# A change to a kernel

A Trainium2 kernel in Tile. Each change is traced through the code before it is run; then its result is given, and at the end why.

## The inputs

From the reference program:

~~~python
D_MODEL = 1024
BATCH = 1
SEQ = 512
DEPTH = 2
HEAD_DIM = 64
EPS = 1e-6
LRU_WIDTH = D_MODEL // 2
LRU_BLOCKS = 8
LRU_BLOCK = LRU_WIDTH // LRU_BLOCKS
LRU_CONV = 4
LRU_C = 8.0
SB_HEADS = 8
SB_WIDTH = SB_HEADS * HEAD_DIM
Q_BLOCK = 128
N_EVEN_SPLITS = 5
SWA_HEADS = D_MODEL // HEAD_DIM
SWA_KV_HEADS = 4
SWA_GROUP = SWA_HEADS // SWA_KV_HEADS
WINDOW = 128
D_FF = 2816
FFN_CONV = 3
N_EVEN = (DEPTH + 1) // 2
N_ODD = DEPTH // 2
N_MIXERS = 2
N_A = (DEPTH + 1) // 2
N_B = DEPTH // 2
N_SUB = 3
FFN_RES = 0.5
MLA_HEADS = 16
Q_LORA = 384
KV_LORA = 256
QK_NOPE = 64
QK_ROPE = 32
V_HEAD = 64
ROPE_THETA = 10000.0
DIL_GROUPS = ((128, 1), (512, 4), (2048, 16))
N_GROUPS = 3
DIL_HEADS = 16
DIL_HEAD_DIM = 64
DIL_BLOCK = 128
DIL_WIDTH = DIL_HEADS * DIL_HEAD_DIM
N_BUCKETS = 32
MAX_DISTANCE = 2048
_drawn_inputs = setup_inputs
def setup_inputs(seed=0):
    out = dict(first_inputs(seed))
    for name, value in second_inputs(seed + 1).items():
        if name != "x":
            out[name + "_2"] = value
    return out
def setup_inputs(seed=0):
    import zlib
    import numpy as np
    out = dict(_drawn_inputs(seed))
    spreads = {}
    factors = {'norm_mix_g': 8.0,
     'norm_ffn_g': 6.512,
     'ev_conv_b': 3.673,
     'ev_ba': 8.0,
     'ev_bx': 8.0,
     'ev_qn_g': 8.0,
     'ev_kn_g': 8.0,
     'od_qn_g': 8.0,
     'od_kn_g': 8.0,
     'od_sinks': 60.288,
     'ffn_conv_b': 8.0,
     'mla_q_norm_2': 64.0,
     'mla_kv_norm_2': 26.176,
     'norm_pre_2': 8.0,
     'norm_post_2': 8.0,
     'b_mod_2': 8.0,
     'ffn_w_gate_2': 3.416,
     'ffn_w_up_2': 3.176,
     'ffn_w_down_2': 3.186,
     'mla_w_in_2': 3.182,
     'mla_w_q_up_2': 3.504,
     'mla_w_kv_up_2': 3.199,
     'mla_w_o_2': 3.22,
     'dil_w_in_2': 3.238,
     'dil_w_o_2': 3.248,
     'rel_bias_2': 36.19}
    for name, (base, spread) in spreads.items():
        noise = np.random.default_rng([zlib.crc32(name.encode()), seed]).standard_normal(out[name].shape)
        drawn = base * np.exp(spread * noise) if base else spread * noise
        out[name] = __import__('jax').numpy.asarray(drawn.astype(out[name].dtype))
    for name, factor in factors.items():
        out[name] = (out[name] * factor).astype(out[name].dtype)
    return out
~~~

## The kernel

This version passes the check below. Parts that the changes do not touch are left out, as marked.

~~~python
from contextlib import ExitStack
import numpy as np
import concourse.bass as bass
import concourse.tile as tile
from concourse import mybir
F32 = mybir.dt.float32
F32R = mybir.dt.float32r
I32 = mybir.dt.int32
AF = mybir.ActivationFunctionType
ALU = mybir.AluOpType
PSUM = bass.MemoryType.PSUM
DRAM = bass.MemoryType.DRAM
SEQ, D, FF = 512, 1024, 2816
NB = D // 128
NFF = FF // 128
FF_PARTS = ((0, 6), (6, 4), (10, 6), (16, 6))
EPS = 1e-6
NEG = -1e30
ADA_LAG = 3
FIFTH_AFTER = 3
AHEAD = {2: 4, 8: 2}
SPREAD = {0: (4, 6)}
END_AFTER = dict(ffn=(0, 1, 2, 4), mixer=(0, 1, 2, 4, 5))
HALVES = (slice(0, 256), slice(256, 512))
FULL = slice(0, 512)
SLOTS = dict(h=16, y=9, o=12, v=8, t=12)
BANKS = dict(A=3, B=2, C=2, D=1)
NRAW = 3
NHL = 4
F1 = ("ffn_w_gate", "ffn_w_up", "ffn_w_down")
F2 = ("ffn_w_gate_2", "ffn_w_up_2", "ffn_w_down_2")
FIFTH = [(0, 4, 0, 128, "tt"), (4, 4, 0, 128, "tt"), (0, NB, 128, 128)]
LATER = [(0, NB, 0, 128), (0, 4, 128, 128, "tt"), (4, 4, 128, 128, "tt")]
WIDE = [(0, 4, 0, 256), (4, 4, 0, 256)]
HEAD_G = ("ev_qn_g", "ev_kn_g", "od_qn_g", "od_kn_g")
def tok_block(t):
    return lambda z: z[:, t * 128:(t + 1) * 128]
def tok_mod4(c):
    return lambda z: z.rearrange("p (m c) -> p c m", c=4)[:, c, :]
class Net:
    def __init__(self, ctx, tc, a):
        self.tc, self.nc, self.a = tc, tc.nc, a
        pool = lambda name, **k: ctx.enter_context(tc.tile_pool(name=name, bufs=1, **k))
        self.const, self.S, self.W, self.small = pool("const"), pool("s"), pool("w"), pool("small")
        self.psp = pool("psp", space=PSUM)
        self.dram = pool("dram", space=DRAM)
        self.queue, self.work = [], []
        self.n_dma = self.n_work = self.n_used = self.n_ring = 0
        self.raw, self.parts = {}, {}
        self.mod, self.gs, self.pg = {}, {}, {}
        self.flip = 0
        self.hold = True
        self.later_work = None
        self.last_silu = None
    def s(self, tag, name, dt=F32):
        return self.S.tile([128, 512], dt, tag=tag, name=name, bufs=SLOTS[tag])
    def s1(self, name, bufs, n=256):
        return self.S.tile([128, n], F32, tag=name, name=name, bufs=bufs)
    def tiny(self, tag, n, bufs=2, dt=F32):
        return self.small.tile([128, n], dt, tag=tag, name=tag, bufs=bufs)
    def ps(self, tag):
        return self.psp.tile([128, 512], F32, tag=tag, name="ps" + tag, bufs=BANKS[tag])
    def act(self, out, in_, func=AF.Copy, **k):
        return self.nc.scalar.activation(out=out, in_=in_, func=func, **k)
    def stt(self, out, in0, scalar, in1, op0=ALU.mult, op1=ALU.mult):
        self.nc.vector.scalar_tensor_tensor(out=out, in0=in0, scalar=scalar, in1=in1, op0=op0, op1=op1)
    def tt(self, out, in0, in1, op=ALU.mult, eng=None):
        (eng or self.nc.vector).tensor_tensor(out=out, in0=in0, in1=in1, op=op)
    def ts(self, out, in0, s1, s2=None, op0=ALU.mult, op1=None):
        k = {} if op1 is None else dict(op1=op1)
        self.nc.vector.tensor_scalar(out=out, in0=in0, scalar1=s1, scalar2=s2, op0=op0, **k)
    def copy(self, out, in_):
        self.nc.vector.tensor_copy(out=out, in_=in_)
    def mm(self, out, lhsT, rhs, start=True, stop=True, **k):
        self.nc.tensor.matmul(out=out, lhsT=lhsT, rhs=rhs, start=start, stop=stop, **k)
    def mm3(self, out, w, a, start, stop):
        self.mm(out, w[0], a[0], start, False)
        self.mm(out, w[0], a[1], False, False)
        self.mm(out, w[1], a[0], False, stop)
    def split(self, hi, lo, src):
        self.act(hi, src)
        self.tt(lo, src, hi, ALU.subtract)
    def hsplit(self, tag, src):
        hi, lo = self.s(tag, "hi", F32R), self.s(tag, "lo", F32R)
        self.split(hi, lo, src)
        return hi, lo
    def table(self, name, after=None):
        ins = self.nc.scalar.preload_act_table_set(name)
        self.after(ins, after)
        return ins
    def after(self, ins, prev):
        if prev is not None:
            self.tc.add_manual_dep(ins.ins, prev.ins.name, mybir.DependencyInfo(
                mybir.DependencyClass.NoSync, mybir.DependencyReason.DATA), reason="order")
    def plan_w(self, name, idx, k0, kt, c0, n, split=None, parts=None, use=True):
        ap = self.a[name]
        for i in idx:
            ap = ap[i]
        ap = ap.rearrange("(j p) n -> p j n", p=128)[:, k0:k0 + kt, c0:c0 + n]
        parts = parts or [(0, kt, c, 128) for c in range(0, n, 128)]
        self.queue.append(dict(ap=ap, kt=kt, n=n, split=split, parts=parts))
        i = len(self.queue) - 1
        if use:
            self.use(*[(i, p) for p in range(len(parts))])
        return i
    def use(self, *pieces):
        self.work += pieces
    def plan_vec(self, sub, vec):
        out = []
        src = self.ada_src[sub].rearrange("(j p) n -> p j n", p=128)
        for h in range(2):
            c0 = (self.ada_col[sub] + vec) * D + h * 512
            out += [dict(ap=src[:, 4 * m:4 * m + 4, c0:c0 + 512], kt=4, n=512, ada=(sub, vec, h, m)) for m in range(2)]
        return out
# ... lines 115 to 129 left out
    def _dma(self, i):
        c = self.queue[i]
        t = self.W.tile([128, 2048], F32, tag="raw", name="raw", bufs=NRAW)
        v = t[:, :c["kt"] * c["n"]].rearrange("p (k n) -> p k n", k=c["kt"])
        self.nc.sync.dma_start(out=v, in_=c["ap"])
        self.raw[i] = v
    def _piece(self, i, part):
        c = self.queue[i]
        raw = self.raw[i]
        if part is None:
            if "first" in c:
                self._first(raw, *c["first"])
# ... lines 142 to 144 left out
        if self.in_ring(i, part):
            hi = self.W.tile([128, 1024], F32R, tag="whi", name="whi", bufs=NHL)
            lo = self.W.tile([128, 1024], F32R, tag="wlo", name="wlo", bufs=NHL)
# ... lines 148 to 158 left out
    def in_ring(self, i, part):
        p = self.queue[i].get("parts")
        return part is not None and (self.queue[i]["split"] is not None or len(p[part]) == 4)
    def _ahead(self, n_hl=NHL):
        while self.n_work < len(self.work):
            i, part = self.work[self.n_work]
            ring = self.in_ring(i, part)
            slot = part is not None and not ring
            if ring and self.n_ring >= self.n_used + n_hl or part is not None and n_hl == 0 or slot and self.hold:
                break
            while self.n_dma < min(len(self.queue), i + NRAW):
# ... lines 170 to 175 left out
    def piece(self):
        key = self.order.pop(0)
        self.n_used += self.in_ring(*key)
        self._ahead()
        return self.parts.pop(key)
    def start(self):
        self.order = [w for w in self.work if w[1] is not None]
        self._ahead(0)
    def _ada(self, raw, sub, vec, h, m):
        self.ada_due(m == 0)
        sc = self.silu_c[0 if sub < 4 else 1]
        if m == 0:
            self.ada_acc = self.s1("ada", 1, 512)
        acc = self.ada_acc
        for k in range(4):
            i = 4 * m + k
            if i == 0:
                self.ts(acc, raw[:, 0, :], sc[:, :1])
            else:
                self.stt(acc, raw[:, k, :], sc[:, i:i + 1], acc, ALU.mult, ALU.add)
        if m:
            self.later_work = (self.n_work + ADA_LAG, lambda: self._ada_sum(acc, sub, vec, h))
    def ada_due(self, now=False):
        if self.later_work and (now or self.n_work >= self.later_work[0]):
            f, self.later_work = self.later_work[1], None
            f()
    def _ada_sum(self, acc, sub, vec, h):
        ps = self.ps("C")
        for g in range(4):
            self.mm(ps[32 * g:32 * g + 32, :128], self.ones[:, :32], acc[:, g * 128:(g + 1) * 128])
        row = self.small.tile([128, 128], F32, tag="adarow", name="adarow", bufs=1)
        self.copy(row, ps[:, :128])
        self.mm(ps[:, 128:256].rearrange("p (r g) -> p r g", g=4), row,
                self.ident.rearrange("p (g r) -> p r g", g=4))
        col = ps[:, 128:132]
        if sub not in self.mod:
# ... lines 212 to 218 left out
        if vec == 1:
            self.scaled_gain(sub)
        if vec == 2 and sub >= 4:
            g = self.tiny("pg", 8, bufs=3)
            c0 = self.colbase["norm_post_2"] + (sub - 4) * 8
            self.stt(g, md[:, 16:24], 1.0 if (sub - 4) % 3 == 1 else 0.5, self.cols[:, c0:c0 + 8])
            self.pg[sub] = g
    def plan_first(self, sub):
        src = self.ada_src[sub].rearrange("(j p) n -> p j n", p=128)
        c0 = self.ada_col[sub] * D
        for k in range(NB):
            ap = src[:, k, c0:c0 + 2 * D].rearrange("p (g n) -> p g n", g=4)
            self.queue.append(dict(ap=ap, kt=4, n=512, first=(sub, k)))
            self.work.append((len(self.queue) - 1, None))
    def _first(self, raw, sub, k):
        sc = self.silu_c[0 if sub < 4 else 1]
        if k == 0:
            self.first_sc = self.s("y", "first_sc").rearrange("p (k m) -> p k m", k=16)
            self.copy(self.first_sc[:, :8, :], sc.unsqueeze(2).to_broadcast([128, 8, 32]))
            self.first_ps = self.ps("D")
        ps = self.first_ps
# ... lines 240 to 243 left out
        row, out = self.s("y", "first_row"), self.ps("B")
        self.copy(row, ps)
        for i in range(4):
            sl = slice(i * 128, (i + 1) * 128)
            self.mm(out[:, sl].rearrange("p (r g) -> p r g", g=4), row[:, sl],
                    self.ident.rearrange("p (g r) -> p r g", g=4))
        md = self.mod[sub] = self.tiny("mod", 24, bufs=4)
        b0 = self.colbase["ada_b" if sub < 4 else "b_mod_2"] + self.ada_bias[sub]
# ... lines 252 to 254 left out
    def scaled_gain(self, sub):
        g = self.gs[sub] = self.tiny("gs", 8, bufs=3)
        self.stt(g, self.mod[sub][:, 8:16], 1.0, self.norm_g(sub), ALU.add, ALU.mult)
    def norm_g(self, sub):
        if sub < 4:
            c0 = self.colbase["norm_ffn_g" if sub % 2 else "norm_mix_g"] + sub // 2 * 8
        else:
            c0 = self.colbase["norm_pre_2"] + (sub - 4) * 8
        return self.cols[:, c0:c0 + 8]
    def col(self, name, i=0):
        c = self.colbase[name] + i
        return self.cols[:, c:c + 1]
    def cload(self, tag, name, n=512):
        t = self.s(tag, name)
        self.nc.scalar.dma_start(out=t[:, :n], in_=self.a[name])
        return t
    def setup(self):
        nc, a, cn = self.nc, self.a, self.const
        self.ident = cn.tile([128, 128], F32, name="ident")
# ... lines 274 to 281 left out
        self.cols = cn.tile([128, n], F32, name="cols")
        stage = [self.s("t", "stage") for _ in range((n + 127) // 128)]
        for k, (name, r) in enumerate(vecs):
# ... lines 285 to 296 left out
            if k == 1:
                nc.scalar.dma_start(out=self.ident, in_=a["k_ident"])
        for name in HEAD_G:
            i, o = divmod(self.colbase[name], 128)
            nc.gpsimd.dma_start(out=stage[i][o:o + 1, :128].rearrange("p (h d) -> p h d", h=2),
                                in_=a[name].unsqueeze(1).to_broadcast([1, 2, 64]))
        for name in ("blk2", "rev"):
            t = cn.tile([128, 128], F32, name=name)
            nc.gpsimd.dma_start(out=t, in_=a["k_" + name])
            setattr(self, name, t)
        self.ones = cn.tile([128, 128], F32, name="ones")
        nc.vector.memset(self.ones, 1.0)
        self.stage = stage
        self.columns(0)
        silu = cn.tile([128, 16], F32, name="silu_c")
        self.act(silu, self.cols[:, :16], AF.Silu)
        self.silu_c = [silu[:, :8], silu[:, 8:]]
        self.ada_src, self.ada_col, self.ada_bias = {}, {}, {}
        for sub in range(10):
            if sub < 4:
                self.ada_src[sub], self.ada_col[sub] = a["ada_w"][sub // 2], 3 * (sub % 2)
                self.ada_bias[sub] = sub * 24
            else:
                self.ada_src[sub], self.ada_col[sub] = a["w_mod_2"][(sub - 4) // 3], 3 * ((sub - 4) % 3)
                self.ada_bias[sub] = (sub - 4) * 24
    def columns(self, i):
        r = min(128, self.cols.shape[1] - 128 * i)
        ps = self.ps("C")
        self.nc.tensor.transpose(out=ps[:, :r], in_=self.stage[i][:r, :128], identity=self.ident[:r, :r])
        self.copy(self.cols[:, 128 * i:128 * i + r], ps[:, :r])
    def load_x(self):
        self.x = [self.const.tile([128, 512], F32, name=f"x{j}") for j in range(NB)]
        self.new_acc()
        for t in range(4):
            xin = [self.s("o", "xin"), self.s("o", "xin")]
            for g in range(2):
                self.nc.sync.dma_start(out=xin[g], in_=self.a["x"][0, t * 128:(t + 1) * 128, g * 512:(g + 1) * 512])
            for g in range(2):
                ps = self.ps("A")
                for i in range(4):
                    self.nc.tensor.transpose(out=ps[:, i * 128:(i + 1) * 128], in_=xin[g][:, i * 128:(i + 1) * 128],
                                             identity=self.ident)
                for i in range(4):
                    j = g * 4 + i
                    src, dst = ps[:, i * 128:(i + 1) * 128], self.x[j][:, t * 128:(t + 1) * 128]
                    if i % 2:
                        self.act(dst, src)
                    else:
                        self.copy(dst, src)
            if t % 2:
                for j in range(NB):
                    self.add_square(t // 2, self.x[j][:, HALVES[t // 2]])
    def store_x(self, half):
        for t in (2 * half, 2 * half + 1):
            for g in range(2):
                ps = self.ps("BC"[g])
                for i in range(4):
                    j = g * 4 + i
                    self.nc.tensor.transpose(out=ps[:, i * 128:(i + 1) * 128],
                                             in_=self.x[j][:, t * 128:(t + 1) * 128], identity=self.ident)
                o = self.s("t", "xout")
                if g:
                    self.act(o, ps)
                else:
                    self.copy(o, ps)
                self.nc.sync.dma_start(out=self.a["out"][0, t * 128:(t + 1) * 128, g * 512:(g + 1) * 512], in_=o)
    def new_acc(self):
        self.acc = [None, None]
    def add_square(self, half, src, bank=None):
        first = self.acc[half] is None
        if bank:
            sq = self.s1("sq", 3)
            self.act(sq, src, AF.Square)
            if first:
                self.acc[half] = self.ps(bank)
            self.sum_features(self.acc[half], sq, first)
        elif first:
            self.acc[half] = self.s1(f"acc{half}", 1)
            self.act(self.acc[half], src, AF.Square)
        else:
            sq = self.s1("sq", 3)
            self.act(sq, src, AF.Square)
            self.tt(self.acc[half], self.acc[half], sq, ALU.add)
    def sum_features(self, ps, sq, first):
        for t in range(2):
            sl = slice(t * 128, (t + 1) * 128)
            self.mm(ps[:, sl], sq[:, sl], self.ones, first and t == 0, True, skip_group_check=True)
    def rstd(self, acc, n=D):
        ps = acc
        if acc.shape[-1] == 256:
            ps = self.ps("C")
            self.sum_features(ps, acc, True)
        m, y, w = self.tiny("rm", 2), self.tiny("ry", 2), self.tiny("rw", 2)
        self.ts(m, ps[:, 0:256:128], 1.0 / n, EPS, ALU.mult, ALU.add)
        self.ts(y.bitcast(I32), m.bitcast(I32), 1, None, ALU.logical_shift_right)
        self.ts(y.bitcast(I32), y.bitcast(I32), -1, 0x5F3759DF, ALU.mult, ALU.add)
        for _ in range(3):
            self.stt(w, m, -0.5, y)
            self.tt(w, w, y)
            self.stt(y, w, 1.5, y, ALU.add, ALU.mult)
        for t in range(2):
            d = self.s1("diag", 2, 128)
            self.ts(d, self.ident, y[:, t:t + 1])
            self.mm(ps[:, 256 + t * 128:256 + (t + 1) * 128], self.ones, d, False, True, skip_group_check=True)
        return ps[:, 256:512]
    def modulate(self, sub, half, rb=None):
        if half == 0:
            self.h = ([self.s("h", f"hh{j}", F32R) for j in range(NB)], [self.s("h", f"hl{j}", F32R) for j in range(NB)])
        gs, md, sl = self.gs[sub], self.mod[sub], HALVES[half]
        rb = self.rstd(self.acc[half]) if rb is None else rb
        for j in range(NB):
            u = self.s1("u", 3)
            hh, hl = self.h[0][j][:, sl], self.h[1][j][:, sl]
            self.stt(u, self.x[j][:, sl], gs[:, j:j + 1], rb)
            self.act(hh, u, AF.Identity, bias=md[:, j:j + 1])
            self.stt(hl, u, md[:, j:j + 1], hh, ALU.add, ALU.subtract)
    def proj(self, out, w, acts, kts=range(NB), sl=FULL):
        for i, k in enumerate(kts):
            self.mm3(out[:, sl], (w[0][:, i, :], w[1][:, i, :]), (acts[0][k][:, sl], acts[1][k][:, sl]),
                     i == 0, i == len(kts) - 1)
    def proj_pieces(self, out, pieces, acts, sl):
        ks = [(k0 + i, w[0][:, i, :], w[1][:, i, :]) for k0, w in pieces for i in range(w[0].shape[1])]
        for n, (k, wh, wl) in enumerate(ks):
            self.mm3(out[:, sl], (wh, wl), (acts[0][k][:, sl], acts[1][k][:, sl]), n == 0, n == len(ks) - 1)
    def fifth(self):
        return [(0, self.piece()), (4, self.piece())]
    def proj_halves(self, outs, acts):
        ws = [self.fifth() if i == 4 else [(0, self.piece())] for i in range(len(outs))]
        for sl in HALVES:
            for out, w in zip(outs, ws):
                self.proj_pieces(out, w, acts, sl)
    def proj_next(self, tag, acts, kts=range(NB)):
        w = self.piece()
        ps = self.ps(tag)
        self.proj(ps, w, acts, kts)
        return ps
    def value_half(self, p, ws, acts, tb, tag, ptag):
        kts = [(k0 + i, w[0][:, i, :], w[1][:, i, :]) for k0, w in ws for i in range(w[0].shape[1])]
        ps = self.ps(ptag)
        for i in range(2):
            cut = tb(2 * p + i)
            o = ps[:, i * 256:(i + 1) * 256]
            for n, (k, wh, wl) in enumerate(kts):
                h, l = cut(acts[0][k]), cut(acts[1][k])
                self.mm(o, h, wh, n == 0, False)
                self.mm(o, h, wl, False, False)
# ... lines 443 to 446 left out
    def values_from(self, ws, acts, tb=tok_block, tag="v", ptag="A"):
        return [v for p in range(2) for v in self.value_half(p, ws, acts, tb, tag, ptag)]
    def values(self, acts, tb=tok_block, tag="v", ptag="A"):
        w0 = self.piece()
        w1 = self.piece()
        return self.values_from([(0, w0), (4, w1)], acts, tb, tag, ptag)
    def pair_and_values(self, acts, then=None):
# ... lines 454 to 457 left out
        for p, sl in enumerate(HALVES):
            for i in range(2):
                self.proj(outs[i], w[i], acts, sl=sl)
            if p and then:
                then(outs[0])
            v += self.value_half(p, [(0, w[2]), (4, w[3])], acts, tok_block, "v", "B")
            if p and then:
                then(outs[1])
            self.proj_pieces(outs[2], w5, acts, sl)
        return outs, v
    def plan_out(self, name, idx, k0, kt):
        for c in range(4):
            self.plan_w(name, idx, k0, kt, c * 256, 256)
    def plan_wide(self, name, idx, k0, kt):
        n = 1024 // kt
        for c in range(0, D, n):
            self.plan_w(name, idx, k0, kt, c, n, parts=[(0, kt, 0, n)])
    def plan_last(self, name, idx, k0, kt, tags=["vt"] * NB):
        if kt in (4, NB):
            self.plan_wide(name, idx, k0, 4)
            k0 += 4
        if kt == 4:
            return
        for c in range(4):
            self.plan_w(name, idx, k0, 4, c * 256, 256,
                        parts=[(0, 4, i * 128, 128, tags[2 * c + i]) for i in range(2)])
        if kt < NB:
            self.plan_wide(name, idx, k0 + 4, kt - 4)
    def plan_mixer_out(self, sub, name):
        k0 = AHEAD.get(sub, 0)
        if k0:
            self.plan_wide(name, (0,), 0, k0)
        self.plan_last(name, (0,), k0, NB - k0, ["tt"] * 4 + ["to"] * 4)
    def wide_pieces(self, kt):
        m = NB // kt
        for q in range(kt):
            w = self.piece()
            for i in range(m):
                sl = slice(i * 128, (i + 1) * 128)
                yield w[0][:, :, sl], w[1][:, :, sl]
    def last_pieces(self, kt):
        out = [[] for _ in range(NB)]
        if kt in (4, NB):
            for o, w in zip(out, self.wide_pieces(4)):
                o.append((0, w))
        if kt == 4:
            return out
        for o in out:
            o.append((4 if kt == NB else 0, self.piece()))
        if kt < NB:
            for o, w in zip(out, self.wide_pieces(kt - 4)):
                o.append((4, w))
        return out
    def out_part(self, sub, acts, kts, mode, nxt=None, ws=None):
        if mode in ("first", "mid"):
            for j, w in enumerate(ws or (self.piece() for _ in range(NB))):
                ps = self.ps("A")
                self.proj(ps, w, acts, kts)
                self.finish_block(sub, j, ps, FULL, mode)
            return
        self.ada_due(True)
        self.new_acc()
        ws = self.last_pieces(len(kts))
        self.hold = True
        ends = [self.end_half(sub, half, nxt) for half in range(2)]
        for half in range(2):
            sl = HALVES[half]
            for j in range(NB):
                ps = self.ps("A")
                ks = [(k0 + i, w[0][:, i, :], w[1][:, i, :]) for k0, w in ws[j] for i in range(w[0].shape[1])]
                for n, (i, wh, wl) in enumerate(ks):
                    k = kts[i]
                    self.mm3(ps[:, sl], (wh, wl), (acts[0][k][:, sl], acts[1][k][:, sl]), n == 0, n == len(ks) - 1)
                self.finish_block(sub, j, ps, sl, mode)
                if half and j in END_AFTER["mixer" if mode == "only" else "ffn"]:
                    next(ends[0], None)
                if half and j == FIFTH_AFTER:
                    self.hold = False
                    self._ahead()
                    self.hold = True
        for end in ends:
            for _ in end:
                pass
    def finish_block(self, sub, j, ps, sl, mode):
        last = mode in ("last", "only")
        if sub < 4:
            x = self.x[j][:, sl]
            self.stt(x, ps[:, sl], self.mod[sub][:, 16 + j:17 + j], x, ALU.mult, ALU.add)
            if last:
                self.add_square(sl.start // 256, x)
            return
        y = self.y[j][:, sl]
        if mode in ("first", "only"):
            self.act(y, ps[:, sl])
        else:
            self.tt(y, ps[:, sl], y, ALU.add)
        if last:
            self.add_square(sl.start // 256, y)
    def end_half(self, sub, half, nxt):
        sl = HALVES[half]
        if sub >= 4:
            rb = self.rstd(self.acc[half])
            self.acc[half] = None
            yield
            for j in range(NB):
                u = self.s1("u", 3)
                x = self.x[j][:, sl]
                self.stt(u, self.y[j][:, sl], self.pg[sub][:, j:j + 1], rb)
                self.tt(x, x, u, ALU.add, self.nc.gpsimd if j % 2 else None)
                if nxt is not None:
                    self.add_square(half, x, "C")
                if j == 3:
                    yield
            yield
        if nxt is None:
            self.store_x(half)
            return
        rb = self.rstd(self.acc[half])
        yield
        self.modulate(nxt, half, rb)
    def out_splits(self, sub, o):
        for t in o:
            k = len(self.outs[0])
            tags = "hh" if k < AHEAD.get(sub, 0) else "vy"
            hi, lo = (self.s(tag, n, F32R) for tag, n in zip(tags, ("hi", "lo")))
            self.split(hi, lo, t)
            self.outs[0].append(hi)
            self.outs[1].append(lo)
    def mixer_out_first(self, sub, o):
        self.outs = ([], [])
        if sub >= 4:
            self.y = [self.s("o", f"y{j}") for j in range(NB)]
        n = AHEAD.get(sub, 0)
        if n:
            self.out_splits(sub, o[:n])
            self.out_part(sub, self.outs, range(n), "first", ws=self.wide_pieces(n))
    def mixer_out(self, sub, o, nxt):
        n = AHEAD.get(sub, 0)
        self.out_splits(sub, o[n:])
        self.hold = False
        self.out_part(sub, self.outs, range(n, NB), "last" if n else "only", nxt=nxt)
    def plan_ffn(self, names, idx):
        for k0, kt in FF_PARTS:
            for c in range(k0, k0 + kt, 2):
                parts = FIFTH if c == 2 else None
                g = self.plan_w(names[0], idx, 0, NB, c * 128, 256, parts=parts, use=False)
                u = self.plan_w(names[1], idx, 0, NB, c * 128, 256, use=False)
                if c == 2:
                    self.use((g, 0), (g, 1), (u, 0), (g, 2), (u, 1))
                else:
                    self.use((g, 0), (u, 0), (g, 1), (u, 1))
            (self.plan_last if k0 + kt == NFF else self.plan_out)(names[2], idx, k0, kt)
    def ffn(self, sub, nxt, conv=None):
        self.hold = False
        if sub >= 4:
            self.y = [self.s("y", f"y{j}") for j in range(NB)]
        for k0, kt in FF_PARTS:
            hid = ([], [])
            for b in range(k0, k0 + kt):
# ... lines 617 to 625 left out
                s = self.s("t", "act")
                if conv is None:
                    self.last_silu = self.act(s, psg, AF.Silu)
                else:
                    cw = lambda t: self.col("ffn_conv_w", conv * 66 + t * NFF + b)
                    self.act(s, psg, AF.Identity, scale=cw(2), bias=self.col("ffn_conv_b", conv * NFF + b))
                    self.stt(s[:, 1:], psg[:, :511], cw(1), s[:, 1:], ALU.mult, ALU.add)
                    self.stt(s[:, 2:], psg[:, :510], cw(0), s[:, 2:], ALU.mult, ALU.add)
                    self.last_silu = self.act(s, s, AF.Silu)
                self.tt(s, s, psu)
                hi, lo = self.hsplit("o", s)
                hid[0].append(hi)
                hid[1].append(lo)
            self.out_part(sub, hid, range(kt), "first" if k0 == 0 else "last" if k0 + kt == NFF else "mid", nxt=nxt)
    def rsqrt(self, m, y, w, ss, n):
        self.ts(m, ss, 1.0 / n, EPS, ALU.mult, ALU.add)
        self.act(y, m, AF.Ln)
        self.act(y, y, AF.Exp, scale=-0.5)
        self.stt(w, m, -0.5, y)
        self.tt(w, w, y)
        self.stt(y, w, 1.5, y, ALU.add, ALU.mult)
    def head_rstd(self, ps):
        sq = self.s("t", "hsq")
        self.act(sq, ps, AF.Square)
        ss = self.ps("C")
        self.mm(ss, self.blk2, sq)
        m, y, w = self.s("t", "rsm"), self.s("t", "rsy"), self.s("t", "rsw")
        self.rsqrt(m, y, w, ss, 64)
        return y
    def kz_tiles(self, tag):
        out = []
        for e in range(2):
            t = self.s(tag, "kz")
            self.nc.gpsimd.memset(t[64 * (1 - e):64 * (1 - e) + 64, :], 0.0)
            out.append(t)
        return out
    def transpose4(self, blocks, perm=None, tag="t"):
        ps, t, n = self.ps("C"), self.s(tag, "pt"), 128 * len(blocks)
        for i, b in enumerate(blocks):
            self.nc.tensor.transpose(out=ps[:, i * 128:(i + 1) * 128], in_=b,
                                     identity=self.ident if perm is None else perm)
        self.flip ^= 1
        if self.flip:
            self.act(t[:, :n], ps[:, :n])
        else:
            self.copy(t[:, :n], ps[:, :n])
        return t
    def add_max(self, out, ps, bias, m):
        self.nc.vector.tensor_tensor_reduce(out=out, in0=ps, in1=bias, scale=1.0, scalar=-3e38, op0=ALU.add,
                                            op1=ALU.max, accum_out=m)
    def plan_even(self):
# ... lines 677 to 688 left out
    def lru_rate(self):
        lam = self.cols[:, self.colbase["ev_lam"]:self.colbase["ev_lam"] + 4]
        e, t, s2, p = (self.tiny(f"lr{i}", 4, 1) for i in range(4))
        self.act(e, lam, AF.Abs)
        self.act(e, e, AF.Exp, scale=-1.0)
        self.ts(t, e, 2.0, None, ALU.add)
        self.nc.vector.reciprocal(out=t, in_=t)
# ... lines 696 to 701 left out
        self.tt(p, p, t)
        self.ts(e, lam, -1.0, 0.0, ALU.mult, ALU.max)
        self.stt(p, p, 2.0, e, ALU.mult, ALU.add)
        self.ts(p, p, -8.0)
        return p
    def even(self, sub, nxt):
        nc, a = self.nc, self.a
        c = self.s("v", "consts")
# ... lines 710 to 725 left out
        for b in range(4):
            ps = outs[b]
            cw = lambda t: self.col("ev_conv_w", t * 4 + b)
            x = self.s("o", "xc")
            self.act(x, ps, AF.Identity, scale=cw(3), bias=self.col("ev_conv_b", b))
            for sh in (1, 2, 3):
                self.stt(x[:, sh:], ps[:, :512 - sh], cw(3 - sh), x[:, sh:], ALU.mult, ALU.add)
            xc.append(x)
        gates = []
        for b in range(4):
            for e, bias in ((0, "ev_ba"), (1, "ev_bx")):
                ps = self.ps("B")
                self.mm(ps, bd[e][:, b, :], xc[b])
                t = self.s("t", "gate")
                last = self.act(t, ps, AF.Sigmoid, bias=self.col(bias, b))
                gates.append(t)
        th, ra = [], []
        for b in range(4):
            t = self.s("t", "th")
            last = self.act(t, gates[2 * b], AF.Tanh, scale=cl[:, b:b + 1])
            th.append(t)
        le = self.table("natural_log_exp_and_others", last)
        for b in range(4):
            t = self.s("o", "a")
            last = self.act(t, gates[2 * b], AF.Exp, scale=cl[:, b:b + 1])
            self.after(last, le)
            ra.append(t)
        sq = self.table("sqrt_and_others", last)
        o = [None] * 8
        for b in range(4):
            m, r, i = gates[2 * b], th[b], gates[2 * b + 1]
            self.act(m, ra[b], AF.Square)
            self.stt(r, m, 1.0, r, ALU.add, ALU.mult)
            self.tt(i, i, xc[b])
            last = self.act(r, r, AF.Sqrt, scale=-1.0)
            self.after(last, sq)
            self.tt(i, i, r)
            h = o[b] = self.s("y", "hr")
            nc.vector.tensor_tensor_scan(out=h, data0=ra[b], data1=i, initial=0.0, op0=ALU.mult, op1=ALU.add)
        v = [self.values(self.h), None]
        for b in range(4):
            ps = self.proj_next("A", self.h)
            g = self.s("o", "gelu")
            ins = self.act(g, ps, AF.Gelu_apprx_tanh)
            self.after(ins, last)
            self.tt(o[b], o[b], g)
        g8 = self.tiny("g8", 1, 1)
        self.ts(g8, self.col("ev_qn_g"), 0.125)
        self.table("natural_log_exp_and_others", ins)
        def q_keys():
            ps = self.proj_next("C", self.h)
            q = self.s("o", "q")
            self.stt(q, ps, g8, self.head_rstd(ps))
            return q
        def k_keys():
            ps = self.proj_next("C", self.h)
            y = self.head_rstd(ps)
            ks = self.kz_tiles("o")
            for e in range(2):
                sl = slice(64 * e, 64 * e + 64)
                self.stt(ks[e][sl], ps[sl], self.col("ev_kn_g")[sl], y[sl])
            return ks
        cur = (q_keys(), k_keys())
# ... lines 789 to 795 left out
        self.mixer_out_first(sub, [])
        self.mixer_out(sub, o, nxt)
    def stick_logits(self, q, kz):
        za0, zb0, za1, zb1, zc = (self.ps(t) for t in "AABBA")
# ... lines 800 to 802 left out
        for e in range(2):
            for kb in (0, 1, 3, 2):
                i, c0, n = where[e][kb]
                self.mm(banks[i][:, c0:c0 + n], kz[e][:, kb * 128:(kb + 1) * 128], q[:, kb * 128:],
                        start=(kb in (0, 1)) or (kb == 2 and e == 0), skip_group_check=True)
        one = (lambda u: u[:, :128]), [[1, 128]]
        ends = (lambda u: u.rearrange("p (b c) -> p b c", c=128)[:, 0:4:3, :]), [[0, 2], [1, 128]]
# ... lines 810 to 812 left out
        for z, (sel, pat) in zip(banks, diag):
            t = self.s("o", "sp")
            self.act(t, z, AF.Abs)
            self.act(t, t, AF.Exp, scale=-1.0)
            self.act(t, t, AF.Ln, bias=1.0)
            self.stt(t, z, 0.0, t, ALU.max, ALU.add)
            self.nc.gpsimd.affine_select(out=sel(t), in_=sel(t), pattern=pat, base=0, channel_multiplier=-1,
                                         compare_op=ALU.is_gt, fill=0.0)
# ... lines 821 to 841 left out
        yb = self.ps("D")
# ... lines 843 to 851 left out
    def window_scores(self, q, kz, bias, rq=None, sink=None, stats=None):
# ... lines 853 to 855 left out
        def cuts(n):
            k0 = 0 if n else 128
            return [(slice(e * 256 + k0, (e + 1) * 256), slice(2 * n + e, 2 * n + e + 1)) for e in range(2)]
        def exps(n):
            for sl, i in cuts(n):
                self.act(st[n][:, sl], st[n][:, sl], AF.Exp, bias=nm[:, i], scale=1.0 if rq is None else rq[:, i],
                         accum_out=sm[:, i])
        for n in range(4):
# ... lines 864 to 871 left out
            c = slice(2 * n, 2 * n + 2)
            if n % 2 and rq is not None:
                c = slice(2 * n - 2, 2 * n + 2)
                self.tt(m[:, c], m[:, c], rq[:, c])
                self.tt(by(m[:, c]), by(m[:, c]), sink.unsqueeze(1).to_broadcast([128, 2, 2]), ALU.max)
            if n % 2 or rq is None:
                self.ts(nm[:, c], m[:, c], -1.0)
                for i in range(n - 1 if rq is not None else n, n + 1):
                    exps(i)
        if sink is None:
            self.copy(stats[0], by(m))
            self.copy(stats[1], by(sm))
            return st
        es = self.tiny("wes", 8, 3)
# ... lines 886 to 893 left out
    def window_out(self, st, v, v0, perm=None):
        po = self.ps("D")
        for n in range(4):
            parts = (0, 1) if n else (1,)
            bl = [(e, pr) for pr in parts for e in range(2)]
            pt = self.transpose4([st[n][:, e * 256 + pr * 128:e * 256 + pr * 128 + 128] for e, pr in bl], perm)
            for i, (e, pr) in enumerate(bl):
                self.mm(po[64 * e:64 * e + 64, n * 128:(n + 1) * 128], v[n - 1 + pr][:, v0[e]:v0[e] + 64],
                        pt[:, i * 128:(i + 1) * 128], start=pr == parts[0], stop=pr == 1)
        return po
    def plan_odd(self):
        for c in (1024, 1280, 0, 256, 512, 768):
            self.plan_w("od_w_in", (0,), 0, NB, c, 256, parts={1280: WIDE, 0: FIFTH}.get(c))
        self.plan_mixer_out(2, "od_w_out")
    def odd(self, sub, nxt):
        nc, a = self.nc, self.a
        mask = self.cload("v", "k_band", 256)
        sk = self.tiny("sinks", 16, 1)
        nc.scalar.dma_start(out=sk, in_=bass.AP(a["od_sinks"].tensor, 0, [[0, 128], [1, 16]]))
        g8 = self.tiny("g8", 1, 1)
        self.ts(g8, self.col("od_qn_g"), 0.125)
        self.table("natural_log_exp_and_others", self.last_silu)
        kz = []
        def keys(ps):
            kn = self.s("t", "kn")
            self.stt(kn, ps, self.col("od_kn_g"), self.head_rstd(ps))
            for g in range(2):
                ks = self.kz_tiles("o")
                for e in range(2):
                    src, dst = kn[64 * g:64 * g + 64], ks[e][64 * e:64 * e + 64]
                    if e == g:
                        self.copy(dst, src)
                    else:
                        nc.gpsimd.dma_start(out=dst, in_=src)
                kz.append(ks)
        outs, v = self.pair_and_values(self.h, keys)
        def query(ps=None):
            ps = ps or self.proj_next("A", self.h)
            q, sq, ss = self.s("o", "q"), self.s("t", "hsq"), self.ps("C")
            self.act(sq, ps, AF.Square)
            self.act(q, ps, scale=g8)
            for n in range(4):
                self.mm(ss[:, n * 128:(n + 1) * 128], sq[:, n * 128:(n + 1) * 128], self.blk2)
            m, y, w = (self.tiny(n, 8, 3) for n in ("qm", "qy", "qw"))
            self.rsqrt(m, y, w, ss[:, ::64], 64)
            return q, y
        o, st, q = [], {}, {0: query(outs[2])}
        q[1] = query()
        for j in range(NB + 1):
# ... lines 943 to 949 left out
            if j:
# ... lines 951 to 953 left out
                o.append(y)
        self.mixer_out(sub, o, nxt)
    def plan_mla(self):
        for c, n in ((384, 256), (0, 256), (256, 128), (544, 128)):
            self.plan_w("mla_w_in_2", (0,), 0, NB, c, n, parts=FIFTH[:2] if c == 256 else None)
        for qd in range(4):
            kv = self.plan_w("mla_w_kv_up_2", (0,), 0, 2, qd * 512, 512, split=self.split_kv_up, parts=[0, 1])
            q = self.plan_w("mla_w_q_up_2", (0,), 0, 3, qd * 384, 384, split=self.split_q_up, parts=[0, 1], use=False)
            self.use((q, 0), (q, 1))
        self.plan_mixer_out(5, "mla_w_o_2")
    def split_q_up(self, raw, hi, lo, part):
        rv = raw.rearrange("p k (h c) -> p k h c", h=4)
        hv = hi[:, :768].rearrange("p (k n) -> p k n", k=3)
        lv = lo[:, :768].rearrange("p (k n) -> p k n", k=3)
        for e, moves in ((0, ((0, 0, 96), (80, 96, 16), (64, 112, 16))),
                         (1, ((64, 0, 32), (80, 32, 16), (64, 48, 16), (0, 64, 64)))):
            for src, dst, n in moves:
                c = 128 * e + dst
                self.split(hv[:, :, c:c + n], lv[:, :, c:c + n], rv[:, :, 2 * part + e, src:src + n])
        return hv, lv
    def split_kv_up(self, raw, hi, lo, part):
        hv, lv = hi[:, :512], lo[:, :512]
        v4 = lambda t: t.rearrange("p (k h c) -> p k h c", k=2, h=4)
        self.split(v4(hv), v4(lv), raw.rearrange("p k (h t c) -> p k t h c", h=4, t=2)[:, :, part])
        return hv.rearrange("p (k n) -> p k n", k=2), lv.rearrange("p (k n) -> p k n", k=2)
    def latent_norm(self, lat, gain, n):
        acc = [None, None]
        for half in range(2):
            self.new_acc()
            for t in lat:
                self.add_square(half, t[:, HALVES[half]])
            acc[half] = self.acc[half]
        out = ([], [])
        for _ in lat:
            out[0].append(self.s("o", "lath", F32R))
            out[1].append(self.s("o", "latl", F32R))
        for half in range(2):
            sl = HALVES[half]
            rb = self.rstd(acc[half], n)
            for i, t in enumerate(lat):
                u = self.s1("u", 3)
                self.stt(u, t[:, sl], self.col(gain, i), rb)
                self.split(out[0][i][:, sl], out[1][i][:, sl], u)
        return out
    def mla(self, sub, nxt):
        tabs = [self.cload("v", "k_cse"), self.cload("v", "k_cso")]
        mask = self.cload("o", "k_causal")
# ... lines 1001 to 1022 left out
        def keys_values(qd):
            w = self.piece()
            kf = []
            for pr in range(2):
                ps = self.ps("A")
                self.proj(ps, cut(w, 128 * pr), ckv, range(2))
                for e in range(2):
                    t = self.s("h", "kf")
                    own, oth = slice(64 * e, 64 * e + 64), slice(64 - 64 * e, 128 - 64 * e)
                    self.act(t[own], ps[own])
                    self.copy(t[oth], krp[oth])
                    kf.append(t)
            kv[qd] = (kf, self.values_from([(0, self.piece())], ckv))
        def queries():
            w = self.piece()
            out = []
            for e in range(2):
                ps = self.ps("A")
                self.proj(ps, cut(w, 128 * e), cq, range(3))
                t = self.s("h", "q")
                self.tt(t, ps, tabs[e])
                out.append(t)
            return out
# ... lines 1046 to 1058 left out
                po = self.ps("D")
# ... lines 1060 to 1070 left out
        self.mixer_out_first(sub, [])
        self.mixer_out(sub, o, nxt)
    def causal_scores(self, q, k, mask):
        m, sm = self.tiny("cm", 8, 4), self.tiny("csum", 8, 4)
# ... lines 1075 to 1087 left out
    def causal_transposed(self, st):
        blk = lambda n, kb: st[n][:, kb * 128:(kb + 1) * 128]
        ta = self.transpose4([blk(n, 0) for n in range(4)], tag="h")
        tb = self.transpose4([blk(1, 1), blk(2, 1), blk(3, 1), blk(3, 3)], tag="h")
        tc = self.transpose4([blk(2, 2), blk(3, 2)], tag="h")
        return {0: (ta, 0), 1: (tb, 0), 3: (tb, 384), 2: (tc, 0)}
# ... lines 1094 to 1112 left out
    def dil_bias(self):
# ... lines 1114 to 1118 left out
        self.bias_dram = self.dram.tile([48, 1024], F32, name="biasvec")
        for i in range(2):
            oh = self.cload("t", f"k_oh{i}")
            ps = self.ps("C")
# ... lines 1123 to 1126 left out
    def bias_tile(self, g, h, out):
        ap = self.bias_dram
        off = (16 * g + h) * 1024 + (0, 384, 640)[g]
        self.nc.scalar.dma_start(out=out, in_=bass.AP(ap.tensor, ap.offset + off, [[1, 128], [1, out.shape[-1]]]))
    def dil_query(self, ps, g, tag):
        t = self.s(tag, "q")
        src = ps.rearrange("p (m c) -> p c m", c=4) if g else ps.rearrange("p (n i) -> p n i", i=128)
        self.act(t.rearrange("p (n i) -> p n i", i=128)[:, :, ::-1], src, scale=0.125)
        return t
    def dil_keys(self, ps, g, tag):
        ks = self.kz_tiles(tag)
        for e in range(2):
            sl = slice(64 * e, 64 * e + 64)
            dst, src = ks[e][sl], ps[sl]
            if g:
                dst, src = dst.rearrange("p (c m) -> p c m", c=4), src.rearrange("p (m c) -> p c m", c=4)
            if e:
                self.act(dst, src)
            else:
                self.copy(dst, src)
        return ks
    def dilated(self, sub, nxt):
        st0 = self.tiny("st0", 128, 1)
        st0v = st0.rearrange("p (n t h) -> p n t h", n=4, t=2)
        v, qk, bias, ahead = {}, {}, {}, []
        def load0(j):
            bias[j] = self.s("v", "bias0")
            for e in range(2):
                self.bias_tile(0, 2 * j + e, bias[j][:, e * 256:(e + 1) * 256])
        def project0(j):
# ... lines 1157 to 1165 left out
            qk[j] = self.dil_query(outs[0], 0, "o"), self.dil_keys(outs[1], 0, "o")
            if j % 2 == 0 and j:
                v[j // 2] = self.values(self.h)
        u0, st = [], {}
# ... lines 1170 to 1184 left out
        def project12(j):
            if j % 2 == 0:
                v[j // 2] = [self.values(self.h, tok_mod4) for _ in range(2)]
            out = []
            for g in (1, 2):
                q = self.dil_query(self.proj_next("A", self.h), g, "o")
                out.append((q, self.dil_keys(self.proj_next("A", self.h), g, "o")))
            qk[j] = out
        project12(0)
        ps = self.ps("C")
        sel = self.ident.rearrange("p (i c) -> p c i", c=4)
        for c in range(4):
            for n in range(4):
# ... lines 1198 to 1202 left out
        for n in range(4):
            q0 = 32 * (3 - n)
            self.copy(sv[q0:q0 + 32], pv[q0:q0 + 32, :, n])
        s0 = st0p.rearrange("p (c t h) -> p t h c", c=4, t=2)
        w = {}
        for j in range(NB + 1):
# ... lines 1209 to 1214 left out
            if j:
                self.dil_out(j - 1, w.pop(j - 1), v[(j - 1) // 2], u0[j - 1])
        self.mixer_out(sub, u0, nxt)
    def dil_scores(self, j, qk, s0):
        nc = self.nc
# ... lines 1220 to 1223 left out
        for g in range(2):
            q, kz = qk[g]
            for e in range(2):
                bt = self.s1("bias12", 4, 128)
                self.bias_tile(1 + g, 2 * j + e, bt)
                ps, s = self.ps("B"), self.s("t", "sc")
# ... lines 1230 to 1258 left out
        lw = self.s("t", "lw")
        self.copy(lw.rearrange("p (c e d) -> p c e d", c=4, e=2),
                  w0.rearrange("p (e c) -> p c e", e=2).unsqueeze(3).to_broadcast([128, 4, 2, 64]))
        return sc, lw
    def dil_out(self, j, w, v, u0):
        sc, lw = w
        pw = self.ps("C")
# ... lines 1266 to 1270 left out
        po = self.ps("D")
# ... lines 1272 to 1280 left out
def body(tc, a, subs=range(10)):
    subs = list(subs)
    with ExitStack() as ctx:
# ... lines 1284 to 1289 left out
        n.load_x()
        rb = [n.rstd(acc) for acc in n.acc]
        n.start()
        n.modulate(subs[0], 0, rb[0])
# ... lines 1294 to 1298 left out
        for i, sub in enumerate(subs):
            run(n, sub, subs[i + 1] if i + 1 < len(subs) else None)
def plan(n, subs):
# ... lines 1302 to 1309 left out
    for i, sub in enumerate(subs):
# ... lines 1311 to 1321 left out
        else:
            n.plan_ffn(F2, ((sub - 4) // 3, 0 if (sub - 4) % 3 == 0 else 1))
        for nxt in subs[i + 1:i + (3 if sub not in (0, 2, 5) else 2)]:
            if nxt not in done and (nxt == subs[i + 1] or subs[i + 1] in (2, 5)):
                extra = extra + [c for v in (0, 1, 2) for c in n.plan_vec(nxt, v)]
                done.add(nxt)
        n.spread(extra, q0, w0, *SPREAD.get(sub, (6, 10)))
        extra = []
def run(n, sub, nxt):
    if sub == 0:
        n.even(sub, nxt)
    elif sub == 2:
        n.odd(sub, nxt)
    elif sub == 5:
        n.mla(sub, nxt)
    elif sub == 8:
        n.dilated(sub, nxt)
    else:
        n.ffn(sub, nxt, conv=sub // 2 if sub < 4 else None)
def buckets(dist):
    f = np.float32
    d = np.maximum(dist, 1).astype(f)
    large = 16 + (np.log(d / f(16)) / f(np.log(2048 / 16)) * f(16)).astype(np.int32)
    return np.where(dist < 16, dist, np.minimum(large, 31))
def constants():
# ... lines 1347 to 1363 left out
    scale = 96.0 ** -0.5
# ... lines 1365 to 1367 left out
    k["k_c4"] = np.tile(c2, (4, 1)).astype(f)
    k["k_s4"] = np.tile(s2, (4, 1)).astype(f)
# ... lines 1370 to 1387 left out
def kernel(**inputs):
# ... lines 1389 to 1392 left out
    for name, value in {**inputs, **constants()}.items():
        v = np.ascontiguousarray(value)
        arrays[f"in_{name}_dram"] = v
        aps[name] = nc.dram_tensor(f"in_{name}_dram", v.shape, mybir.dt.from_np(v.dtype), kind="ExternalInput").ap()
    aps["out"] = nc.dram_tensor("out_0_dram", (1, SEQ, D), F32, kind="ExternalOutput").ap()
# ... lines 1398 to 1402 left out
~~~

## The check

Each version is built for the chip and then run in the instruction-level simulator with its race detector on. The run must end, and the outputs must be finite and agree with the reference within bounds. A version can fail by a data race, a semaphore race, a deadlock, NaN or inf, wrong values, a read of memory that it has not written, or a refusal by the build. The simulator fills memory that was never written with NaN and refuses most reads of bytes that still belong to an earlier tile. Tile gives a tile its slot at its first write; tiles of one tag take their slots in the order in which the code first writes them, while other ready work may be reordered; a deadlock over slots is found when the kernel is built.

## Change 1, to the kernel above

~~~diff
--- before.py
+++ after.py
@@ -44,6 +44,7 @@
         self.const, self.S, self.W, self.small = pool("const"), pool("s"), pool("w"), pool("small")
         self.psp = pool("psp", space=PSUM)
         self.dram = pool("dram", space=DRAM)
+        self.xt, self.yt = [], {}
         self.queue, self.work = [], []
         self.n_dma = self.n_work = self.n_used = self.n_ring = 0
         self.raw, self.parts = {}, {}
@@ -346,6 +347,19 @@
             if t % 2:
                 for j in range(NB):
                     self.add_square(t // 2, self.x[j][:, HALVES[t // 2]])
+    def x_by_token(self):
+        for t in range(4):
+            self.xt.append([])
+            for g in range(2):
+                ps, o = self.ps("BC"[g]), self.s("h", "xt")
+                for i in range(4):
+                    self.nc.tensor.transpose(out=ps[:, i * 128:(i + 1) * 128],
+                                             in_=self.x[4 * g + i][:, t * 128:(t + 1) * 128], identity=self.ident)
+                if g:
+                    self.act(o, ps)
+                else:
+                    self.copy(o, ps)
+                self.xt[t].append(o)
     def store_x(self, half):
         for t in (2 * half, 2 * half + 1):
             for g in range(2):
@@ -381,10 +395,10 @@
         for t in range(2):
             sl = slice(t * 128, (t + 1) * 128)
             self.mm(ps[:, sl], sq[:, sl], self.ones, first and t == 0, True, skip_group_check=True)
-    def rstd(self, acc, n=D):
+    def token_rstd(self, acc, n=D, bank="C"):
         ps = acc
         if acc.shape[-1] == 256:
-            ps = self.ps("C")
+            ps = self.ps(bank)
             self.sum_features(ps, acc, True)
         m, y, w = self.tiny("rm", 2), self.tiny("ry", 2), self.tiny("rw", 2)
         self.ts(m, ps[:, 0:256:128], 1.0 / n, EPS, ALU.mult, ALU.add)
@@ -394,6 +408,9 @@
             self.stt(w, m, -0.5, y)
             self.tt(w, w, y)
             self.stt(y, w, 1.5, y, ALU.add, ALU.mult)
+        return ps, y
+    def rstd(self, acc, n=D):
+        ps, y = self.token_rstd(acc, n)
         for t in range(2):
             d = self.s1("diag", 2, 128)
             self.ts(d, self.ident, y[:, t:t + 1])
@@ -517,6 +534,8 @@
             return
         self.ada_due(True)
         self.new_acc()
+        if nxt is None and sub >= 4:
+            self.x_by_token()
         ws = self.last_pieces(len(kts))
         self.hold = True
         ends = [self.end_half(sub, half, nxt) for half in range(2)]
@@ -553,8 +572,26 @@
             self.tt(y, ps[:, sl], y, ALU.add)
         if last:
             self.add_square(sl.start // 256, y)
+        if last and self.xt:
+            if j in (3, 4):
+                self.yt[sl.start, j // 4] = [self.ps("BC"[j // 4]) for _ in range(2)]
+            for i in range(4) if j == 3 else [j][:j // 4]:
+                u = self.s1("u", 3)
+                self.act(u, self.y[i][:, sl], scale=self.pg[sub][:, i:i + 1])
+                for t in range(2):
+                    self.nc.tensor.transpose(out=self.yt[sl.start, i // 4][t][:, i % 4 * 128:(i % 4 + 1) * 128],
+                                             in_=u[:, t * 128:(t + 1) * 128], identity=self.ident)
     def end_half(self, sub, half, nxt):
         sl = HALVES[half]
+        if self.xt:
+            _, r = self.token_rstd(self.acc[half], bank="D")
+            yield
+            for t in range(2):
+                for g in range(2):
+                    o, n = self.xt[2 * half + t][g], 2 * half + t
+                    self.stt(o, self.yt[sl.start, g][t], r[:, t:t + 1], o, ALU.mult, ALU.add)
+                    self.nc.sync.dma_start(out=self.a["out"][0, n * 128:(n + 1) * 128, g * 512:(g + 1) * 512], in_=o)
+            return
         if sub >= 4:
             rb = self.rstd(self.acc[half])
             self.acc[half] = None
~~~

### Trace

1. Hunks in order.
- `__init__`: adds `self.xt = []`, `self.yt = {}`; no buffers.
- `x_by_token`: 8 PSUM tiles alternating tags B and C, 8 SBUF tiles of tag "h", 32 transposes of `self.x`, 8 evacuations.
- `rstd` is split: `token_rstd` returns `ps, y` and takes a `bank`; `rstd` keeps the diagonal matmuls on tag C.
- `out_part`: calls `x_by_token` when `nxt is None and sub >= 4`, which is sub 9 only.
- `finish_block`: 2 B tiles at j=3, 2 C tiles at j=4 per half, stored in `self.yt`; scaled `u` tiles (tag "u", 3 slots) transposed into them.
- `end_half`: new branch with `token_rstd(..., bank="D")`, one yield, four `stt` into `xt` tiles and four output DMAs.

2. The `rstd` split. Existing callers get the default "C" and the same instruction sequence, and `ps, y` feed the unchanged `for t in range(2)` loop. Identical code is emitted for them.

3. Tag "h" slots. `SLOTS["h"]` is 16. On entry to the ffn of sub 9, `modulate` holds 8 `hh` plus 8 `hl`, so all 16 are taken. Does the first `xt` write wait on something that comes later? The readers of `self.h` are the gate and up projections (lines 617 to 625, left out), which belong to the `for b` loop and precede the last `out_part`. `out_part` reads `hid` from `self.hsplit("o", s)`, not tag "h". `plan_last(names[2], idx, k0, kt)` uses `tags=["vt"] * NB`, so the weight pieces planned with those tags take "v" and "t" by their names; the lines that use those tags (148 to 158) are left out. With `nxt` None no `modulate` follows. The 8 `xt` tiles thus take slots freed by earlier projections, and 8 ≤ 16.

4. `x_by_token` on B and C. Trip t=0,g=0 writes a B tile in columns 0:128 to 384:512 from `x[0..3]`, tokens 0:128, and `self.copy(o, ps)` reads all 512 columns. Trip t=3,g=1 writes a C tile from `x[4..7]`, tokens 384:512, read by `self.act`. Every column is written, and each tile is released by its own evacuation. Four fp32 transposes in one bank overwrite disjoint columns; the Trainium skill, "PSUM — Partial Sum Buffer", states that several transposes packed in a bank are fine as nothing accumulates. Is `x` final here? For sub 9 the only writer was `self.tt(x, x, u, ...)` in `end_half`, which the new branch skips, so `x` is the residual input that is wanted. `self.ada_due(True)` runs before, so any pending `_ada_sum` C tile is created and consumed ahead of these.

5. The loop `range(4) if j == 3 else [j][:j // 4]`. j=0,1,2: `[j][:0]` is empty. j=3: i=0..3, into `yt[start, 0]`, created on the same trip. j=4: `yt[start, 1]` created, i=4, columns 0:128. j=7: i=7, columns 384:512. Each of the four tiles receives four column blocks. `u` is [128, 256], `self.y[i][:, sl]` is [128, 256], and `y[i]` for i ≤ j has had its last add. `scale=self.pg[sub][:, i:i + 1]` is an fp32 SBUF pointer; `pg[9]` is written in `_ada_sum` at `vec == 2`, and the old `end_half` read it later, so does it exist this early? `self.ada_due(True)` at the head of `out_part` flushes the pending sum. `self._ahead()` inside `piece()` may queue ada work, but no sub follows 9, and no vector of sub 9 planned under earlier subs is shown to be outstanding; `spread` is left out.

6. PSUM slot order, half 0. B has 2 slots, C has 2. j=3 takes both B slots, j=4 both C slots. They are released only by the `stt` reads in `ends[0]`. Between, `ps("A")` alone is used by `out_part`; `add_square(sl.start // 256, y)` has no bank and uses `acc0` in SBUF. No other B or C tile is first written in half 0.

7. Half 1. Mode is "last", so `END_AFTER["ffn"]` = (0, 1, 2, 4). After j=0, `next(ends[0])` runs `token_rstd` on tag D up to the yield. After j=1, `next` runs the four `stt` and four DMAs and returns. After j=2 and j=4, `next(ends[0], None)` returns None on the finished generator. The new B tiles are first written at j=3 and the new C tiles at j=4, both after the releasing reads in code order. Could the reads wait on anything behind the new writes? They need `r`, from D matmuls on `acc0`, complete at the end of half 0, and the `xt` tiles from step 4. Neither depends on half 1's transposes, so no cycle forms. Had the bank been C, `token_rstd` would have waited on its own consumers; `bank="D"` avoids that.

8. Tag D, one slot. Earlier D tiles (`first_ps`, `yb`, `po`) are consumed in earlier subs. For half 0 the D tile is released by `self.ts(m, ps[:, 0:256:128], ...)`; half 1's D tile is written in the final `for end in ends` loop, afterwards. `sum_features(ps, acc, True)` starts only t=0; t=1 overwrites columns 128:256 whose bits the start cleared. Columns 0 and 128 are written. `self.acc[half]` is read when the generator first runs: `acc[0]` is complete after half 0, `acc[1]` after half 1, both [128, 256]. Tiles "rm", "ry", "rw" have 2 slots and the two halves use one each; `r` of half 0 is last read at j=1.

9. `self._ahead()` at `j == FIFTH_AFTER` in half 1, while B is held: for sub 9 `last_pieces` has already drawn the last pieces, and the printed loop ends when `n_work` reaches `len(self.work)`. Its body is partly left out.

10. Values. Old: x + y·pg·rstd by feature, then transposed. New: `stt(o, yt, r[:, t:t+1], o, mult, add)` = (y·pg)ᵀ·rstd + xᵀ. `sum_features` uses `sq[:, sl]` as lhsT, so the partition of `r` is the token within block t of the half, the same as the partition of `yt[...][t]`. Index n = 2·half + t picks `xt[n][g]` and output rows n·128; g picks features g·512, matching `4 * g + i` and `i // 4`. n=0..3, g=0..1 cover the output once. The `stt` has one PSUM tensor input, an SBUF input and an SBUF scalar, all from partition 0, which is legal. The `xt` tiles are F32 by the default `dt`, so nothing is rounded, and the DMA reads SBUF without a cast. Tile orders each DMA after the `stt` on `o`.

11. Weighing. No race, unwritten read or value error appeared, and no pool grows. The riskiest new access is the first write of half 1's `yt` tiles into B and C, whose slots are all held by half 0; it is closed by `next(ends[0], None)` at j=1 emitting the reads before j=3. The forecast is a pass.

Verdict before the run: it passes the check (chance of passing: 86 in 100).

### Result

The version passed the check.

## Why change 1 passed

A near version read memory that it had not written, or went out of bounds:

~~~text
RuntimeError: Attempt to read data for psum tensor psB_31265 (id: 1236) accessed memory that's potentially conflicting with
  - psB_31046 (line 63, 
~~~

From that version to this one:

~~~diff
--- before.py
+++ after.py
@@ -574,11 +574,12 @@
             self.add_square(sl.start // 256, y)
         if last and self.xt:
-            u = self.s1("u", 3)
-            self.act(u, y, scale=self.pg[sub][:, j:j + 1])
-            if j % 4 == 0:
-                self.yt[j // 4] = [self.ps("BC"[j // 4]) for _ in range(2)]
-            for t in range(2):
-                self.nc.tensor.transpose(out=self.yt[j // 4][t][:, j % 4 * 128:(j % 4 + 1) * 128],
-                                         in_=u[:, t * 128:(t + 1) * 128], identity=self.ident)
+            if j in (3, 4):
+                self.yt[sl.start, j // 4] = [self.ps("BC"[j // 4]) for _ in range(2)]
+            for i in range(4) if j == 3 else [j][:j // 4]:
+                u = self.s1("u", 3)
+                self.act(u, self.y[i][:, sl], scale=self.pg[sub][:, i:i + 1])
+                for t in range(2):
+                    self.nc.tensor.transpose(out=self.yt[sl.start, i // 4][t][:, i % 4 * 128:(i % 4 + 1) * 128],
+                                             in_=u[:, t * 128:(t + 1) * 128], identity=self.ident)
     def end_half(self, sub, half, nxt):
         sl = HALVES[half]
@@ -589,5 +590,5 @@
                 for g in range(2):
                     o, n = self.xt[2 * half + t][g], 2 * half + t
-                    self.stt(o, self.yt[g][t], r[:, t:t + 1], o, ALU.mult, ALU.add)
+                    self.stt(o, self.yt[sl.start, g][t], r[:, t:t + 1], o, ALU.mult, ALU.add)
                     self.nc.sync.dma_start(out=self.a["out"][0, n * 128:(n + 1) * 128, g * 512:(g + 1) * 512], in_=o)
             return
~~~

The easiest place to break is the hand-over of the two B slots between halves. Half 0's `yt` tiles hold them until the `stt` reads in `end_half`, which a generator emits late: `next(ends[0], None)` after j=0 of half 1 runs to the `yield`, and after j=1 emits the reads.

The near version keyed by `self.yt[j // 4]` and made new tiles at `j % 4 == 0`. At j=0 of half 1 it replaced `self.yt[0]`, so the reads after j=1 took half 1's B tiles. Those then had columns 0:256 written (j=0, 1), while `stt` reads all 512. Columns 256:512 still belonged to an earlier tile. The message shows this: a read of psB_31265 conflicting with psB_31046, likely an earlier B tile in that slot. The deciding rule is the checker's refusal of such a read; the lookup order comes from the code.

Two things differ, and by the code either one makes half 0's late reads look up half 0's tiles. The key `self.yt[sl.start, g]` keeps half 0's tiles under their name. `if j in (3, 4)` makes half 1's B tiles, and puts their first write, after the reads that free the 2 slots. Neither was run alone.

On a chip the near version would likely add stale and wrong-half data without an error (not run).

The trace in hindsight. The forecast was right. Step 7 decided it: reads emitted after j=1, new B tiles at j=3, C tiles at j=4. Step 5 followed the key `yt[start, 0]` but never asked what half 0's late reads look up, which is where the near version failed. Steps 3, 5 and 9 rested on left-out lines: the readers of `self.h` and the weight tags, the timing of `pg[9]` under `spread`, and the body of `_ahead`. The pass settles all three for the build and the simulator: the "h" slots free in time, `pg[9]` exists before j=3, and no slot cycle forms on B or C.

To carry over. When tiles kept in a dict are read by a generator that resumes later, check which tile the key names at the resume and whether all its columns are written by then. Check also that the next tiles of that tag are first written after those reads in code order, or that those reads wait on nothing behind the new writes.
